# A change to a kernel

A Trainium2 kernel in Tile. Each change is traced through the code before it is run; then its result is given, and at the end why.

## The inputs

From the reference program:

~~~python
D_MODEL = 1024
BATCH = 1
SEQ = 1024
DEPTH = 1
ATTN_WIDTH = D_MODEL // 2
CONV_WIDTH = D_MODEL - ATTN_WIDTH
N_ATTN_HEADS = 4
ATTN_HEAD_DIM = ATTN_WIDTH // N_ATTN_HEADS // 2
CONV_GROUPS = 8
CONV_K = 3
D_FF = 2816
FFN_CONV_K = 3
Q_BLOCK = 128
LN_EPS = 1e-5
RMS_EPS = 1e-5
DEEPNORM_ALPHA = (2.0 * DEPTH) ** 0.25
DEEPNORM_BETA = (8.0 * DEPTH) ** -0.25
QK_COLS = N_ATTN_HEADS * 2 * ATTN_HEAD_DIM
IN_COLS = 2 * QK_COLS + ATTN_WIDTH + 3 * CONV_WIDTH
kernel_name = "hymba_diffattn_shortconv_convglu_deepnorm"
_drawn_inputs = setup_inputs
def setup_inputs(seed: int = 0) -> dict:
    key = jax.random.key(seed)
    ks = jax.random.split(key, 20)
    L = DEPTH
    x = jax.random.normal(ks[0], (BATCH, SEQ, D_MODEL), jnp.float32)
    col_scale = jnp.concatenate([
        jnp.ones((2 * QK_COLS,), jnp.float32),
        jnp.full((ATTN_WIDTH,), DEEPNORM_BETA, jnp.float32),
        jnp.ones((2 * CONV_WIDTH,), jnp.float32),
        jnp.full((CONV_WIDTH,), DEEPNORM_BETA, jnp.float32)])
    w_in = jax.random.normal(ks[1], (L, D_MODEL, IN_COLS), jnp.float32) * D_MODEL ** -0.5 * col_scale
    lambda_q1 = 0.1 * jax.random.normal(ks[2], (L, ATTN_HEAD_DIM), jnp.float32)
    lambda_k1 = 0.1 * jax.random.normal(ks[3], (L, ATTN_HEAD_DIM), jnp.float32)
    lambda_q2 = 0.1 * jax.random.normal(ks[4], (L, ATTN_HEAD_DIM), jnp.float32)
    lambda_k2 = 0.1 * jax.random.normal(ks[5], (L, ATTN_HEAD_DIM), jnp.float32)
    attn_norm_g = 1.0 + 0.02 * jax.random.normal(ks[6], (L, 2 * ATTN_HEAD_DIM), jnp.float32)
    conv_w = jax.random.normal(ks[7], (L, CONV_K, CONV_WIDTH), jnp.float32) * CONV_K ** -0.5
    w_out = jax.random.normal(ks[8], (L, D_MODEL, D_MODEL), jnp.float32) * D_MODEL ** -0.5 * DEEPNORM_BETA
    ln1_g = 1.0 + 0.02 * jax.random.normal(ks[9], (L, D_MODEL), jnp.float32)
    ln1_b = 0.02 * jax.random.normal(ks[10], (L, D_MODEL), jnp.float32)
    ffn_w_up = jax.random.normal(ks[11], (L, D_MODEL, 2 * D_FF), jnp.float32) * D_MODEL ** -0.5 * DEEPNORM_BETA
    ffn_conv_w = jax.random.normal(ks[12], (L, FFN_CONV_K, D_FF), jnp.float32) * FFN_CONV_K ** -0.5
    ffn_conv_b = 0.02 * jax.random.normal(ks[13], (L, D_FF), jnp.float32)
    ffn_w_down = jax.random.normal(ks[14], (L, D_FF, D_MODEL), jnp.float32) * D_FF ** -0.5 * DEEPNORM_BETA
    ln2_g = 1.0 + 0.02 * jax.random.normal(ks[15], (L, D_MODEL), jnp.float32)
    ln2_b = 0.02 * jax.random.normal(ks[16], (L, D_MODEL), jnp.float32)
    return {"x": x, "w_in": w_in, "lambda_q1": lambda_q1, "lambda_k1": lambda_k1,
            "lambda_q2": lambda_q2, "lambda_k2": lambda_k2, "attn_norm_g": attn_norm_g,
            "conv_w": conv_w, "w_out": w_out, "ln1_g": ln1_g, "ln1_b": ln1_b,
            "ffn_w_up": ffn_w_up, "ffn_conv_w": ffn_conv_w, "ffn_conv_b": ffn_conv_b,
            "ffn_w_down": ffn_w_down, "ln2_g": ln2_g, "ln2_b": ln2_b}
def setup_inputs(seed=0):
    import zlib
    import numpy as np
    out = dict(_drawn_inputs(seed))
    spreads = {}
    factors = {'lambda_k2': 6.639,
     'attn_norm_g': 22.299,
     'ln1_g': 7.709,
     'ln1_b': 8.021,
     'ffn_conv_b': 8.0,
     'ln2_g': 8.202,
     'ln2_b': 8.185}
    for name, (base, spread) in spreads.items():
        noise = np.random.default_rng([zlib.crc32(name.encode()), seed]).standard_normal(out[name].shape)
        drawn = base * np.exp(spread * noise) if base else spread * noise
        out[name] = __import__('jax').numpy.asarray(drawn.astype(out[name].dtype))
    for name, factor in factors.items():
        out[name] = (out[name] * factor).astype(out[name].dtype)
    return out
~~~

## The kernel

This version passes the check below.

~~~python
from contextlib import ExitStack
import concourse.bass as bass
import concourse.tile as tile
from concourse import mybir
from concourse.masks import make_identity
from concourse._compat import with_exitstack
F32 = mybir.dt.float32
F32R = mybir.dt.float32r
BF16 = mybir.dt.bfloat16
AF = mybir.ActivationFunctionType
ALU = mybir.AluOpType
AX = mybir.AxisListType
PSUM = bass.MemoryType.PSUM
P = 128
S = 1024
D = 1024
NT = S // P
NK = D // P
H = 4
DH = 64
FF = 2816
NF = FF // P
ALPHA = 2.0 ** 0.25
LAM_INIT = 0.8 - 0.6
EPS = 1e-5
QC = 256
NEG = -1e30
NKEEP = 3
NEARLY = 4
VORDER = (0, 4, 1, 5, 2, 6, 3, 7)
NWARM = 16
FIN = 5
OWED = (0, 1)
NTHIRD = 7
RMS_AT = [(c, 1) for c in range(4)]
K_ORDER = (4, 5, 0, 1, 2, 6, 7, 3)
OPS = ("11", "t1", "t2", "22", "t3", "21", "t4")
@with_exitstack
def layer_kernel(ctx: ExitStack, tc: tile.TileContext, x, xt, w_in, w_v, lam, vecs, w_out, ln, w_up, w_down, out):
    nc = tc.nc
    V, A, T, G = nc.vector, nc.scalar, nc.tensor, nc.gpsimd
    SQ = nc.sync
    def after(late, early):
        tc.add_manual_dep(late.ins, early.ins.name, mybir.DependencyInfo(
            mybir.DependencyClass.NoSync, mybir.DependencyReason.DATA), reason="order")
    def pool(name, stack=None, side=None, space=None, **kw):
        args = dict(name=name, bufs=1, reuse_waits="tile")
        if space is not None:
            args["space"] = space
        if side is not None:
            args["side"] = side
        return (stack or ctx).enter_context(tc.tile_pool(**args))
    def split(hi, lo, src, scale=None, eng=None):
        if scale is None:
            A.copy(hi, src)
            (eng or V).tensor_tensor(lo, src, hi.bitcast(F32), op=ALU.subtract)
        else:
            A.mul(hi, src, scale)
            V.scalar_tensor_tensor(lo, src, scale, hi.bitcast(F32), op0=ALU.mult, op1=ALU.subtract)
    def mm3(ps, lh, ll, rh, rl, first, last, **kw):
        T.matmul(ps, lh, rh, start=first, stop=False, **kw)
        T.matmul(ps, lh, rl, start=False, stop=False, **kw)
        T.matmul(ps, ll, rh, start=False, stop=last, **kw)
    def parts(ring, a, eng=None):
        v = ring.tile([P, 2, 4, P], F32R, name="a", tag="ring", bufs=RING[0])
        split(v[:, 0], v[:, 1], a, eng=eng)
        return v
    def block_product(ring, ps, a, ops, n, first, v=None):
        v = parts(ring, a) if v is None else v
        hi, lo = v[:, 0], v[:, 1]
        bh, bl = ops[n]
        for k in range(4):
            mm3(ps, hi[:, k, :], lo[:, k, :], bh[:, k, :], bl[:, k, :], first and k == 0, k == 3,
                skip_group_check=True)
    RING = [6]
    def flat(v):
        return v[:, :, :].rearrange("p a b -> p (a b)")
    def pair(ring, tp, wa, wb, ops, X, Z, Y, c11=None, c12=None, early=False, eng=V, ready=None, lean=False):
        a11, a12, a21, a22 = wa[:, 0:4, :], wa[:, 4:8, :], wb[:, 0:4, :], wb[:, 4:8, :]
        def tmp(n):
            return tp.tile([P, 4, P], F32, name=n, tag=n)
        if not early:
            block_product(ring, X, a11, ops, "11", True)
            p1 = flat(tmp("p1"))
            A.copy(p1, X)
        v1 = v2 = None
        if ready:
            v1, s2, v2 = ready
            s1 = None
        else:
            s1 = tmp("s1")
            eng.tensor_tensor(s1, a21, a22, op=ALU.add)
        block_product(ring, Z, s1, ops, "t1", True, v1)
        p5 = flat(tmp("p5"))
        A.copy(p5, Z)
        if not ready:
            s2 = s1 if lean else tmp("s2")
            eng.tensor_tensor(s2, s1, a11, op=ALU.subtract)
        block_product(ring, X, s2, ops, "t2", False, v2)
        u2 = flat(tmp("u2"))
        A.copy(u2, X)
        s4 = s2 if lean else tmp("s1")
        eng.tensor_tensor(s4, a12, s2, op=ALU.subtract)
        block_product(ring, Z, s4, ops, "22", False)
        c12 = u2 if c12 is None else c12
        V.tensor_tensor(c12, Z, u2, op=ALU.add)
        s3 = a21 if lean else tmp("s2")
        eng.tensor_tensor(s3, a11, a21, op=ALU.subtract)
        block_product(ring, X, s3, ops, "t3", False)
        V.tensor_tensor(p5, X, p5, op=ALU.add)
        if not early:
            Y = Z if Y is None else Y
            block_product(ring, Y, a12, ops, "21", True)
            c11 = p1 if c11 is None else c11
            V.tensor_tensor(c11, Y, p1, op=ALU.add)
        block_product(ring, X, a22, ops, "t4", False)
        return c11, c12, X, p5
    const = pool("const")
    dram = ctx.enter_context(tc.tile_pool(name="dram", bufs=1, space=bass.MemoryType.DRAM))
    act_d = dram.tile([NF, P, S], F32, name="act_d")
    h1_d = dram.tile([NT, P, D], F32, name="h1_d")
    v_d = dram.tile([2, P, H, NT, P], F32, name="v_d")
    cat_d = [[dram.tile([P, 512], F32, name=f"cat_d{k}_{c}") for c in range(2)] for k in range(8)]
    ident = const.tile([P, P], F32, name="ident")
    make_identity(nc, ident)
    identb = const.tile([P, P], BF16, name="identb")
    G.tensor_copy(identb, ident)
    mhalf = const.tile([P, 1], F32, name="mhalf")
    G.memset(mhalf, -0.5)
    epsc = const.tile([P, 1], F32, name="epsc")
    G.memset(epsc, EPS)
    ones = const.tile([P, P], F32R, name="ones")
    maskb = const.tile([P, P], BF16, name="maskb")
    G.memset(maskb, 0.0)
    G.affine_select(out=maskb, in_=maskb, pattern=[[-1, P]], compare_op=ALU.is_ge, fill=NEG,
                    base=0, channel_multiplier=1)
    G.memset(ones.bitcast(F32), 1.0 / P)
    xop_st, ab = ExitStack(), ExitStack()
    xop = {n: pool(f"xop_{n}", xop_st) for n in OPS}
    wraw = pool("wraw", side="right")
    xb = {n: [xop[n].tile([P, 4, 512], F32R, name=f"xb_{n}{c}", tag=f"xb_{n}{c}") for c in "hl"] for n in OPS}
    p_tr = pool("p_tr", ab, space=PSUM)
    p_pj = pool("p_pj", ab, space=PSUM)
    p_pv = pool("p_pv", ab, space=PSUM)
    st0 = ExitStack()
    ini = pool("ini", st0, side="right")
    p_in = pool("p_in", st0, space=PSUM, side="right")
    xpl = [pool(f"xs{i}", st0, side="right") for i in range(2)]
    xs = {t: xpl[i // 5].tile([P, NK, P], F32, name=f"xt{t}", tag="xt", bufs=(5, 3)[i // 5])
          for i, t in enumerate(VORDER)}
    wv = []
    NRAW = 3
    def load_wv(k0):
        raw = wraw.tile([P, 2, 512], F32, name=f"wv{k0}_r", tag="wr", bufs=NRAW)
        w_ = ini.tile([P, 2, 2, 512], F32R, name=f"wv{k0}_s", tag="wv", bufs=4)
        wv.extend((w_[:, 0, i, :], w_[:, 1, i, :]) for i in range(2))
        parts = ((0, 1), (1, 2)) if k0 == 0 else ((0, 2),)
        def load(i):
            a, b = parts[i]
            SQ.dma_start(raw[:, a:b, :], w_v[:, k0 + a:k0 + b, :])
            split(w_[:, 0, a:b, :], w_[:, 1, a:b, :], raw[:, a:b, :])
        return load
    def put(n, ts, v, eng=None):
        split(xb[n][0][:, :, ts], xb[n][1][:, :, ts], v, eng=eng)
    vparts = {}
    def x_operands(t, halves=(0, 1)):
        vp = vparts.get(t) or [None] * NK
        for i in halves:
            src = xs[t][:, 4 * i:4 * i + 4, :]
            ts = slice(t % 4 * P, (t % 4 + 1) * P)
            n = ("11", "21") if t < 4 else (None, "22")
            if n[i]:
                put(n[i], ts, src)
                vp[4 * i:4 * i + 4] = [[xb[n[i]][c][:, k, ts] for c in range(2)] for k in range(4)]
            else:
                b12 = ini.tile([P, 2, 4, P], F32R, name=f"b12_{t}", tag="b12", bufs=2)
                split(b12[:, 0], b12[:, 1], src)
                vp[4 * i:4 * i + 4] = [[b12[:, c, k, :] for c in range(2)] for k in range(4)]
        vparts[t] = vp
    def x_combine(t):
        ts = slice((t - 4) * P, (t - 3) * P)
        lo_, hi_ = xs[t][:, 0:4, :], xs[t][:, 4:8, :]
        b11, b21 = xs[t - 4][:, 0:4, :], xs[t - 4][:, 4:8, :]
        def tmp(n, a, b):
            v = ini.tile([P, 4, P], F32, name=n, tag=n if n in ("t1", "t2") else "t34", bufs=2)
            V.tensor_tensor(v, a, b, op=ALU.subtract)
            return v
        t1 = tmp("t1", lo_, b11)
        put("t1", ts, t1)
        t2 = tmp("t2", hi_, t1)
        put("t2", ts, t2)
        t3 = tmp("t3", hi_, lo_)
        put("t3", ts, t3)
        t4 = tmp("t4", b21, t2)
        put("t4", ts, t4)
    def v_mm(ps, t, k):
        xh, xl = vparts[t][k]
        mm3(ps, xh, xl, wv[k][0], wv[k][1], k == 0, k == NK - 1)
    def v_out(ps, t):
        vs = ini.tile([P, 2, 512], F32R, name=f"vs{t}", tag="vs", bufs=2)
        split(vs[:, 0, :], vs[:, 1, :], ps)
        for c in range(2):
            SQ.dma_start(v_d[c][:, :, t, :], vs[:, c, :].bitcast(F32).rearrange("p (h d) -> p h d", h=H))
    pv_ = {}
    def bank_of(t):
        pv_[t] = p_in.tile([P, 512], F32, name=f"vps{t}", tag="v", bufs=4)
    def load_x(t, halves=(0, 1)):
        for i in halves:
            SQ.dma_start(xs[t][:, 4 * i:4 * i + 4, :], xt[t][:, 4 * i:4 * i + 4, :])
    wt = p_tr.tile([P, 4, P], F32, name="wt", tag="tr", bufs=1)
    for i in range(NWARM):
        T.transpose(wt[:, i % 4, :], ident, ident)
    for t in (0, 4):
        bank_of(t)
    load0 = load_wv(0)
    load0(0)
    load_x(0, (0,))
    x_operands(0, (0,))
    load0(1)
    load_x(4, (0,))
    x_operands(4, (0,))
    load_wv(2)(0)
    load_x(0, (1,))
    load_x(4, (1,))
    x_operands(0, (1,))
    x_operands(4, (1,))
    load_wv(4)(0)
    load_wv(6)(0)
    for t in VORDER[2:]:
        SQ.dma_start(xs[t], xt[t])
    for k0 in (0, 1, 2, 4, 6):
        for t in (0, 4):
            for k in ((k0,) if k0 < 2 else (k0, k0 + 1)):
                v_mm(pv_[t], t, k)
    for t in (0, 4):
        v_out(pv_[t], t)
    x_operands(VORDER[2])
    for n, t in enumerate(VORDER[2:], 2):
        bank_of(t)
        if n + 1 < NT:
            x_operands(VORDER[n + 1])
        if n % 2 == 0:
            x_combine(VORDER[n - 1])
        elif n == NT - 1:
            x_combine(t)
        for k in range(NK):
            v_mm(pv_[t], t, k)
        v_out(pv_[t], t)
    cols = const.tile([P, vecs.shape[1]], F32, name="cols")
    SQ.dma_start(cols, vecs)
    fcw = lambda j, f: cols[:, j * NF + f:j * NF + f + 1]
    fcb = lambda f: cols[:, 66 + f:67 + f]
    cw = lambda j, c: cols[:, 88 + 4 * j + c:89 + 4 * j + c]
    gm = const.tile([P, 1], F32, name="gm")
    V.tensor_scalar(gm, cols[:, 100:101], -0.5 * (1.0 - LAM_INIT), None, op0=ALU.mult)
    gp = const.tile([P, 1], F32, name="gp")
    V.tensor_scalar(gp, cols[:, 100:101], 1.5 * (1.0 - LAM_INIT), None, op0=ALU.mult)
    lt = ini.tile([P, 4, DH], F32, name="lt")
    SQ.dma_start(lt, lam.rearrange("(o a) d -> o a d", o=1).broadcast_to([P, 4, DH]))
    lp = ini.tile([P, 2, DH], F32, name="lp")
    V.tensor_tensor(lp, lt[:, 0:4:2, :], lt[:, 1:4:2, :], op=ALU.mult)
    ls = const.tile([P, 2], F32, name="ls")
    V.reduce_sum(ls, lp, axis=AX.X)
    le = const.tile([P, 2], F32, name="le")
    A.activation(le, ls, AF.Exp)
    nlam = const.tile([P, 1], F32, name="nlam")
    V.tensor_tensor(nlam, le[:, 1:2], le[:, 0:1], op=ALU.subtract)
    V.tensor_scalar(nlam, nlam, -LAM_INIT, None, op0=ALU.add)
    st0.close()
    p_sc = pool("p_sc", ab, space=PSUM, side="right")
    qk = pool("qk", ab, side="right")
    at = pool("at", ab, side="right")
    wt_ = pool("wtmp", ab, side="right")
    wp = pool("wab", ab, side="right")
    uw = pool("uw", ab, side="right")
    kz = pool("kz", ab, side="right")
    def wpair(f0, f1, src, pl, tags, bufs):
        res = []
        for f, tag, b in zip((f0, f1), tags, bufs):
            w = pl.tile([P, NK, P], F32, name=f"w{f}", tag=tag, bufs=b)
            SQ.dma_start(w, src[f])
            res.append(w)
        return res
    def project(b0, b1, c11=None, c12=None):
        wa, wb = wpair(b0, b1, w_in, wraw, ("wr", "wr"), (NRAW, NRAW))
        X = p_pj.tile([P, 512], F32, name=f"X{b0}", tag="pj", bufs=2)
        Z = p_pj.tile([P, 512], F32, name=f"Z{b0}", tag="pj", bufs=2)
        return pair(wp, wt_, wa, wb, xb, X, Z, None, c11, c12, lean=True)
    RING[0] = 4
    c0, c1 = slice(0, 512), slice(512, 1024)
    klo = []
    for m in range(2):
        kl = kz.tile([P, S], F32R, name=f"klo{m}", tag=f"klo{m}")
        G.memset(kl[(1 - m) * DH:(2 - m) * DH].bitcast(F32), 0.0)
        klo.append(kl)
    rms, post = [], []
    def normalise(h, c, osb):
        sq = at.tile([P, QC], F32, name="sq", tag="sq")
        V.tensor_tensor(sq, osb, osb, op=ALU.mult)
        sqh = at.tile([P, QC], F32R, name="sqh", tag="sqh")
        sql = at.tile([P, QC], F32R, name="sql", tag="sql")
        split(sqh, sql, sq)
        mq = p_pv.tile([P, 512], F32, name="mq", tag="pv", bufs=1)
        T.matmul(mq[:, :QC], ones, sqh, start=True, stop=False)
        T.matmul(mq[:, :QC], ones, sql, start=False, stop=True)
        me = at.tile([P, QC], F32, name="me", tag="sq")
        A.activation(me, mq[:, :QC], AF.Identity, bias=epsc)
        y = at.tile([P, QC], F32, name="y", tag="sql")
        A.activation(y, me, AF.Ln)
        A.activation(y, y, AF.Exp, scale=-0.5)
        G.tensor_tensor(me, me, y, op=ALU.mult)
        G.tensor_tensor(me, me, y, op=ALU.mult)
        G.tensor_scalar(me, me, gm, gp, op0=ALU.mult, op1=ALU.add)
        G.tensor_tensor(y, y, me, op=ALU.mult)
        G.tensor_tensor(osb, y, osb, op=ALU.mult)
        SQ.dma_start(cat_d[h][c // 2][:, c % 2 * QC:(c % 2 + 1) * QC], osb)
    def attention(h):
        q2 = [qk.tile([P, S], F32R, name=f"q{m}_{h}", tag=f"q{m}") for m in range(2)]
        k2 = [qk.tile([P, S], F32R, name=f"k{m}_{h}", tag=f"k{m}") for m in range(2)]
        def put_q(cs, v):
            for m in range(2):
                a_, b_ = slice(m * DH, (m + 1) * DH), slice((1 - m) * DH, (2 - m) * DH)
                A.mul(q2[m][a_, cs], v[a_], DH ** -0.5)
                V.scalar_tensor_tensor(q2[m][b_, cs], v[a_], DH ** -0.5, q2[m][a_, cs].bitcast(F32),
                                       op0=ALU.mult, op1=ALU.subtract)
        def put_k(cs, v):
            for m in range(2):
                a_, b_ = slice(m * DH, (m + 1) * DH), slice((1 - m) * DH, (2 - m) * DH)
                A.copy(k2[m][a_, cs], v[a_])
                A.copy(k2[m][b_, cs], v[a_])
                V.tensor_tensor(klo[m][a_, cs], v[a_], k2[m][a_, cs].bitcast(F32), op=ALU.subtract)
        qa, qb, ka, kb = project(h, H + h)
        put_k(c1, kb)
        put_q(c1, qb)
        put_q(c0, qa)
        put_k(c0, ka)
        vhl = at.tile([P, 2, NT, P], F32R, name=f"vhl{h}", tag="vhl")
        for c in range(2):
            SQ.dma_start(vhl[:, c].bitcast(F32), v_d[c][:, h])
        vh, vl = vhl[:, 0], vhl[:, 1]
        def spread(c, qi, pm, pa):
            i, nkb = 2 * c + qi, 2 * c + 2
            for j0 in range(0, i + 1, 4):
                nj = min(4, i + 1 - j0)
                tp = p_tr.tile([P, 4, P], F32, name="tp", tag="tr", bufs=1)
                for j in range(nj):
                    T.transpose(tp[:, j, :], pm[0][:, (j0 + j) * P:(j0 + j + 1) * P], ident)
                g = pa[j0 // 4]
                split(g[:, 0, 0:nj, qi * P:(qi + 1) * P], g[:, 1, 0:nj, qi * P:(qi + 1) * P], tp[:, :nj, :])
            if qi == 0:
                return
            o = p_pv.tile([P, 512], F32, name="o", tag="pv", bufs=1)
            for j in range(nkb):
                qs = slice(P if j == nkb - 1 else 0, QC)
                mm3(o[:, qs], vh[:, j, :], vl[:, j, :], pa[j // 4][:, 0, j % 4, qs], pa[j // 4][:, 1, j % 4, qs],
                    j == 0, j == nkb - 1, skip_group_check=True)
            osb = at.tile([P, QC], F32, name="osb", tag="osb")
            A.copy(osb, o[:, :QC])
            rms.append(lambda: normalise(h, c, osb))
        for c in range(S // QC):
            nkb = 2 * c + 2
            pa = [at.tile([P, 2, 4, QC], F32R, name=f"pa{h}_{c}_{g}", tag="pa", bufs=2) for g in range((nkb + 3) // 4)]
            for qi in range(2):
                i = 2 * c + qi
                n = (i + 1) * P
                qs = slice(i * P, (i + 1) * P)
                if post:
                    post.pop(0)()
                nm = at.tile([P, 2], F32, name="nm", tag="nm", bufs=3)
                sm = at.tile([P, 2], F32, name="sm", tag="sm", bufs=3)
                pm = []
                for m in range(2):
                    if i >= 4 or m == 0:
                        sc_ = p_sc.tile([P, S], F32, name="sc", tag="sc", bufs=2)
                    sc = sc_[:, m * 512:] if i < 4 else sc_
                    for b0 in range(0, n, 512):
                        b1 = min(n, b0 + 512)
                        bs = slice(b0, max(b1, b0 + 256))
                        T.matmul(sc[:, bs], q2[m][:, qs], k2[m][:, bs], start=True, stop=False)
                        T.matmul(sc[:, bs], q2[m][:, qs], klo[m][:, bs], start=False, stop=b1 < n)
                    T.matmul(sc[:, qs], identb, maskb, start=False, stop=True)
                    V.tensor_reduce(nm[:, m:m + 1], sc[:, :n], axis=AX.X, op=ALU.max, negate=True)
                    if i >= 4 or m == 0:
                        pt_ = at.tile([P, S], F32, name=f"p{m}", tag="p", bufs=3)
                    pt = pt_[:, m * 512:] if i < 4 else pt_
                    A.activation(pt[:, :n], sc[:, :n], AF.Exp, bias=nm[:, m:m + 1], accum_out=sm[:, m:m + 1])
                    pm.append(pt)
                if rms and (c, qi) in RMS_AT:
                    rms.pop(0)()
                rc = at.tile([P, 2], F32, name="rc", tag="rc", bufs=3)
                V.reciprocal(rc, sm)
                cc = at.tile([P, 1], F32, name="cc", tag="cc", bufs=3)
                V.tensor_tensor(cc, rc[:, 1:2], nlam, op=ALU.mult)
                A.mul(pm[0][:, :n], pm[0][:, :n], rc[:, 0:1])
                V.scalar_tensor_tensor(pm[0][:, :n], pm[1][:, :n], cc, pm[0][:, :n],
                                       op0=ALU.mult, op1=ALU.add)
                post.append(lambda c=c, qi=qi, pm=pm, pa=pa: spread(c, qi, pm, pa))
    def convolve(j):
        w = uw.tile([P, S], F32, name=f"w{j}", tag="w")
        u = us[j]
        V.tensor_scalar(w, u[:, 2:S + 2], cw(2, j), None, op0=ALU.mult)
        V.scalar_tensor_tensor(w, u[:, 1:S + 1], cw(1, j), w, op0=ALU.mult, op1=ALU.add)
        V.scalar_tensor_tensor(w, u[:, 0:S], cw(0, j), w, op0=ALU.mult, op1=ALU.add)
        ws[j] = w
    def gate_out(j, halves):
        for cs, v in halves:
            V.tensor_tensor(ws[j][:, cs], v, ws[j][:, cs], op=ALU.mult)
            if j < 3 or cs is c1:
                SQ.dma_start(cat_d[4 + j][cs.start // 512], ws[j][:, cs])
    us, ws = {}, {}
    def new_u(j):
        us[j] = uw.tile([P, S + 2], F32, name=f"u{j}", tag="u")
        G.memset(us[j][:, 0:2], 0.0)
        return us[j][:, 2:514], us[j][:, 514:S + 2]
    def conv_1(j):
        ca, cb, va, vb = project(16 + j, 20 + j, *new_u(j))
        V.tensor_tensor(cb, vb, cb, op=ALU.mult)
        V.tensor_tensor(ca, va, ca, op=ALU.mult)
        convolve(j)
    def conv_2(j):
        ua, ub = new_u(j + 1)
        _, _, ba, bb = project(16 + j + 1, 12 + j, ua, ub)
        gate_out(j, ((c1, bb), (c0, ba)))
    def conv_3(j):
        va, vb, ba, bb = project(20 + j + 1, 12 + j + 1)
        ca, cb = us[j + 1][:, 2:514], us[j + 1][:, 514:S + 2]
        V.tensor_tensor(ca, va, ca, op=ALU.mult)
        V.tensor_tensor(cb, vb, cb, op=ALU.mult)
        convolve(j + 1)
        gate_out(j + 1, ((c0, ba), (c1, bb)))
    fill = [lambda f=f, j=j: f(j) for j in (0, 2) for f in (conv_1, conv_2, conv_3)]
    CONV = (fill[0:1], fill[1:3], fill[3:4], fill[4:6])
    nc.scalar.preload_act_table_set("natural_log_exp_and_others")
    for h in range(H):
        attention(h)
        for step in CONV[h] if h < H - 1 else [post.pop(0)] + CONV[h]:
            step()
        if post:
            post.pop(0)()
    rms.pop(0)()
    xop_st.close()
    RING[0] = 7
    p8_st, hop_st, cp_st, d_st = ExitStack(), ExitStack(), ExitStack(), ExitStack()
    e0 = pool("e0", p8_st)
    cat = {(0, 7): e0.tile([P, 2, 512], F32R, name="c0_7", tag="ring", bufs=RING[0])}
    split(cat[0, 7][:, 0], cat[0, 7][:, 1], ws[3][:, c0])
    ab.close()
    p8 = pool("p8", p8_st, space=PSUM)
    ew = pool("ew", p8_st, side="right")
    late_p = [pool(f"hop{n}", hop_st) for n in range(4)]
    hop = pool("hop", hop_st)
    gp = pool("gp", d_st)
    cc = pool("cc", cp_st, side="right")
    cx = pool("cx", cp_st, side="right")
    cp = pool("cp", cp_st, side="right")
    LATE_OPS = ("t2", "22", "t3", "t4")
    hb = {}
    def wtile(shape, name):
        n = nw[0] % 5
        nw[0] += 1
        if n < NRAW:
            return wraw.tile(shape, F32, name=name, tag="wr", bufs=NRAW)
        return ew.tile(shape, F32, name=name, tag="wg", bufs=5 - NRAW)
    nw = [0]
    def bank(name):
        return p8.tile([P, 512], F32, name=name, tag="b", bufs=8)
    def bcast_row(pl, i, name):
        tl = pl.tile([P, D], F32, name=name, tag=name)
        SQ.dma_start(tl, ln[i:i + 1, :].broadcast_to([P, D]))
        return tl
    def layer_norm(pl, r, dst, gt, bt):
        st = pl.tile([P, 2, 6], F32, name="st", tag="st", bufs=3)
        for i in range(2):
            V.bn_stats(st[:, i, :], r[:, i * 512:(i + 1) * 512])
        mv = pl.tile([P, 2], F32, name="mv", tag="mv", bufs=3)
        V.bn_aggr(mv, st)
        ve = pl.tile([P, 1], F32, name="ve", tag="ve", bufs=3)
        G.tensor_scalar(ve, mv[:, 1:2], EPS, None, op0=ALU.add)
        rs = pl.tile([P, 1], F32, name="rs", tag="rs", bufs=3)
        G.tensor_tensor(rs, ve, mhalf, op=ALU.pow)
        V.scalar_tensor_tensor(r, r, mv[:, 0:1], gt, op0=ALU.subtract, op1=ALU.mult)
        return V.scalar_tensor_tensor(dst, r, rs, bt, op0=ALU.mult, op1=ALU.add)
    def transposed(src, k0):
        ps = p8.tile([P, 4, P], F32, name="trp", tag="b", bufs=8)
        for j in range(4):
            T.transpose(ps[:, j, :], src[:, (k0 + j) * P:(k0 + j + 1) * P], ident)
        return ps
    def put(n, t, v):
        if n not in hb:
            pl = late_p[LATE_OPS.index(n)] if n in LATE_OPS else hop
            hb[n] = [pl.tile([P, 4, 512], F32R, name=f"hb_{n}{c}", tag=f"hb_{n}{c}") for c in "hl"]
        ts = slice(t % 4 * P, (t % 4 + 1) * P)
        split(hb[n][0][:, :, ts], hb[n][1][:, :, ts], v)
    wo = {}
    def weights(i):
        k = K_ORDER[i]
        raw = wtile([P, 2, 512], f"wo{k}_r")
        SQ.dma_start(raw, w_out[k * P:(k + 1) * P, :].rearrange("p (a b) -> p a b", a=2))
        w = late_p[i // 2].tile([P, 4, 512], F32R, name=f"wo{k}", tag=f"hb_{LATE_OPS[i // 2]}{'hl'[i % 2]}")
        split(w[:, 0:2], w[:, 2:4], raw)
        wo[k] = w
    def mixer(i, half):
        k = K_ORDER[i]
        if (half, k) in cat:
            return
        cr = cc.tile([P, 512], F32, name="cr", tag="cr", bufs=4)
        last_load[0] = SQ.dma_start(cr, cat_d[k][half])
        if i < NK - 1:
            c = e0.tile([P, 2, 512], F32R, name=f"c{half}_{k}", tag="ring", bufs=RING[0])
        else:
            c = cx.tile([P, 2, 512], F32R, name=f"c{half}_{k}", tag="c8")
        split(c[:, 0], c[:, 1], cr)
        cat[half, k] = c
    xr, acc, last_norm, last_load = {}, {}, [None], [None]
    def rows(t):
        xr[t] = cx.tile([P, D], F32, name=f"xr{t}", tag="xr", bufs=5)
        d = SQ.dma_start(xr[t], x[t * P:(t + 1) * P, :])
        if t < 2:
            after(d, last_load[0])
    def banks(t):
        acc[t] = [bank(f"op{t}_{d}") for d in range(2)]
    def mms(t, i):
        k = K_ORDER[i]
        c, w, ts = cat[t // 4, k], wo[k], slice(t % 4 * P, (t % 4 + 1) * P)
        for d in range(2):
            mm3(acc[t][d], c[:, 0, ts], c[:, 1, ts], w[:, d], w[:, 2 + d], i == 0, i == NK - 1)
    def norm(t):
        r = xr[t]
        for d in range(2):
            ds_ = slice(d * 512, (d + 1) * 512)
            V.scalar_tensor_tensor(r[:, ds_], r[:, ds_], ALPHA, acc[t][d], op0=ALU.mult, op1=ALU.add)
        last_norm[0] = layer_norm(cp, r, r, g1, b1)
        SQ.dma_start(h1_d[t], r)
    def first_half(t):
        put("11", t, transposed(xr[t], 0))
        put("21", t, transposed(xr[t], 4))
    diff = {}
    def old_rows(t):
        diff[t] = cx.tile([P, 512], F32, name=f"diff{t}", tag="diff", bufs=4)
        SQ.dma_start(diff[t], h1_d[t - 4][:, 0:512])
    def norm_diff(t):
        norm(t)
        V.tensor_tensor(diff[t], xr[t][:, 0:512], diff[t], op=ALU.subtract)
    def second_half(t):
        v = diff[t]
        put("t1", t, transposed(v, 0))
        V.tensor_tensor(v, xr[t][:, 512:D], v, op=ALU.subtract)
    def late(n, t):
        r = xr[t]
        if n == "t2":
            src = diff[t]
        elif n == "22":
            src = r[:, 512:D]
        elif n == "t3":
            src = r[:, 0:512]
            V.tensor_tensor(src, r[:, 512:D], src, op=ALU.subtract)
        else:
            src = cc.tile([P, 512], F32, name=f"b21_{t}", tag="cr", bufs=4)
            SQ.dma_start(src, h1_d[t - 4][:, 512:D])
            V.tensor_tensor(src, src, diff[t], op=ALU.subtract)
        put(n, t, transposed(src, 0))
    early, gates = {}, {}
    def wgate(f):
        w = wtile([P, NK, P], f"w{f}")
        d = SQ.dma_start(w, w_up[f])
        if f in (0, 1, 2, 3, NF):
            after(d, last_load[0])
        return w
    def gate_parts(f):
        w = wgate(f)
        gates[f] = w, parts(e0, w[:, 0:4, :]), parts(e0, w[:, 4:8, :])
    then = {(2, 2): [lambda: norm(1)], (2, 5): [lambda: first_half(0)], (3, 2): [lambda: first_half(1)],
            (3, 6): [lambda: first_half(2)], (4, 5): [lambda: first_half(3)], (7, 4): [lambda: gate_parts(0)],
            (7, 7): [lambda: gate_parts(1)]}
    for i in range(NK):
        then.setdefault((3, i), []).append(lambda i=i: mixer(i, 1))
    for t in range(4, NT - 1):
        then.setdefault((t + 1, 6), []).insert(0, lambda t=t: second_half(t))
    for t in range(2):
        banks(t)
    for i in range(NK):
        weights(i)
        mixer(i, 0)
        if i == 5:
            for t in range(2):
                rows(t)
            g1, b1 = bcast_row(cp, 0, "g1"), bcast_row(cp, 1, "b1")
        for t in range(2):
            mms(t, i)
    for t in range(2, NT):
        banks(t)
        rows(t)
        if t >= 4:
            old_rows(t)
        if t == 2:
            norm(0)
        elif t <= 4:
            norm(t - 1)
        else:
            norm_diff(t - 1)
        for i in range(NK):
            mms(t, i)
            for f in then.get((t, i), ()):
                f()
    def gate_half(f, second):
        if not second:
            X = bank(f"X{f}")
            block_product(e0, X, None, hb, "11", True, gates[f][1])
            p1 = gp.tile([P, 512], F32, name=f"p1_{f}", tag="p1", bufs=1)
            A.copy(p1, X)
            early[f] = [X, p1]
        else:
            X, p1 = early[f]
            Y = bank(f"Y{f}")
            block_product(e0, Y, None, hb, "21", True, gates[f][2])
            c11 = gp.tile([P, 512], F32, name=f"c11_{f}", tag="c11", bufs=NEARLY)
            V.tensor_tensor(c11, Y, p1, op=ALU.add)
            early[f] = gates[f][0], X, c11
    norm_diff(NT - 1)
    gate_half(0, False)
    gate_half(0, True)
    gate_parts(2)
    for t in (4, 5, 6):
        late("t2", t)
    gate_half(1, False)
    second_half(7)
    for t in (4, 5, 6):
        late("22", t)
    late("t2", 7)
    late("22", 7)
    gate_parts(3)
    gate_half(1, True)
    for t in (4, 5):
        late("t3", t)
    gate_half(2, False)
    for t in (6, 7):
        late("t3", t)
    wu0 = wgate(NF)
    s1 = gp.tile([P, 4, P], F32, name="s1_0", tag="s1", bufs=1)
    after(V.tensor_tensor(s1, wu0[:, 0:4, :], wu0[:, 4:8, :], op=ALU.add), last_norm[0])
    v1 = parts(e0, s1)
    gate_half(2, True)
    for t in (4, 5):
        late("t4", t)
    gate_half(3, False)
    for t in (6, 7):
        late("t4", t)
    V.tensor_tensor(s1, s1, early[0][0][:, 0:4, :], op=ALU.subtract)
    ready1 = v1, s1, parts(e0, s1)
    gate_half(3, True)
    cp_st.close()
    e1 = pool("e1", p8_st, side="right")
    dp = pool("dph", d_st)
    HK = NF // 2
    NTAIL, RT = 8, 5
    half1 = [NF - 3, NF - 2] + list(range(HK - 2))
    half2 = list(range(HK - 2, NF - 3)) + [NF - 1]
    def operand(src, which, i, tail=False, eng=None):
        if tail and not (which == "T" and i < HK - NTAIL + RT):
            v = ep.tile([P, 2, 512], F32R, name=f"{which}{i}", tag="ra", bufs=NF - NKEEP)
        else:
            v = e0.tile([P, 2, 512], F32R, name=f"{which}{i}", tag="ring", bufs=RING[0])
        split(v[:, 0, :], v[:, 1, :], src, eng=eng)
        return v
    act, b11, ready = [], [], []
    for f in range(NF):
        if f in early:
            wg, X, c11 = early[f]
        else:
            wg, X, c11 = wgate(f), bank(f"X{f}"), None
        wu = wu0
        if f:
            wu = e1.tile([P, NK, P], F32, name=f"w{NF + f}", tag="wu", bufs=2)
            SQ.dma_start(wu, w_up[NF + f])
        gs = dp.tile([P, S + 2], F32, name=f"gs{f}", tag="gs")
        G.memset(gs[:, 0:2], 0.0)
        if f in early:
            A.copy(gs[:, 2:514], c11)
        Z = bank(f"Z{f}")
        Y = None if f in early else bank(f"Y{f}")
        _, _, ua, ub = pair(e0, dp, wg, wu, hb, X, Z, Y, gs[:, 2:514], gs[:, 514:S + 2], f in early,
                            ready=None if f else ready1)
        if f == NF - 1:
            w2 = e1.tile([P, 2, 512], F32, name="b11_0", tag="wu", bufs=2)
            for i in range(2):
                w = w2[:, i, :]
                SQ.dma_start(w, w_down[half1[i] * P:(half1[i] + 1) * P, c0])
                b11.append(w)
                ready.append((operand(act[half1[i]][:, c0], "S", i), operand(w, "T", i)))
        t_ = dp.tile([P, S], F32, name=f"t{f}", tag="t")
        V.tensor_scalar(t_, gs[:, 2:S + 2], fcw(2, f), fcb(f), op0=ALU.mult, op1=ALU.add)
        V.scalar_tensor_tensor(t_, gs[:, 1:S + 1], fcw(1, f), t_, op0=ALU.mult, op1=ALU.add)
        V.scalar_tensor_tensor(t_, gs[:, 0:S], fcw(0, f), t_, op0=ALU.mult, op1=ALU.add)
        A.activation(t_, t_, AF.Silu)
        a_ = e1.tile([P, S], F32, name=f"act{f}", tag="act", bufs=NKEEP)
        V.tensor_tensor(a_[:, c0], ua, t_[:, c0], op=ALU.mult)
        V.tensor_tensor(a_[:, c1], ub, t_[:, c1], op=ALU.mult)
        if f < NF - NKEEP:
            SQ.dma_start(act_d[f], a_)
        act.append(a_)
    d_st.close()
    hop_st.close()
    e_st = ExitStack()
    ep = pool("eph", e_st)
    def wload(rows_, cols_, tag, also=None):
        res = []
        for k in rows_:
            if also:
                also(k)
            w = ep.tile([P, 512], F32, name=f"{tag}_{k}", tag=tag, bufs=len(rows_))
            SQ.dma_start(w, w_down[k * P:(k + 1) * P, cols_])
            res.append(w)
        return res
    def reload(k):
        if k < NF - NKEEP:
            act[k] = ep.tile([P, S], F32, name=f"ra{k}", tag="ra", bufs=NF - NKEEP)
            SQ.dma_start(act[k], act_d[k])
    def down(k, cols_, tag, bufs):
        w = ep.tile([P, 512], F32, name=f"{tag}_{k}", tag=tag, bufs=bufs)
        SQ.dma_start(w, w_down[k * P:(k + 1) * P, cols_])
        return w
    b12, b22 = [], []
    for i in range(HK + 4):
        if 2 <= i < HK:
            reload(half1[i])
            b11.append(down(half1[i], c0, "b11", HK - 2))
        if 2 <= i < HK + 2:
            reload(half2[i - 2])
            b12.append(down(half1[i - 2], c1, "b12", HK))
        if i >= 4:
            b22.append(down(half2[i - 4], c1, "b2", HK))
    a11, a21 = [act[k][:, c0] for k in half1], [act[k][:, c1] for k in half1]
    a12, a22 = [act[k][:, c0] for k in half2], [act[k][:, c1] for k in half2]
    def residual(half, cols_, tiles):
        for t in range(4):
            SQ.dma_start(tiles[t], h1_d[4 * half + t][:, cols_])
        return tiles
    def rtiles(name, tag, bufs):
        return [ep.tile([P, 512], F32, name=f"{name}_{t}", tag=tag, bufs=bufs) for t in range(4)]
    owed = []
    def mm_row(ps, op, t, first, last):
        s_, t_ = op
        ts = slice(t * P, (t + 1) * P)
        mm3(ps[t], s_[:, 0, ts], s_[:, 1, ts], t_[:, 0, :], t_[:, 1, :], first, last, skip_group_check=True)
    def product(ps, sa, tb, first, ntail=0, done=None, after={}, prompt=False):
        ops = []
        def mms(i, t):
            mm_row(ps, ops[i], t, first and i == 0, i == HK - 1)
            if i == HK - 1:
                if ntail or prompt:
                    done(t)
                else:
                    owed.append(lambda: done(t))
        for i in range(HK):
            tail = i >= HK - ntail
            ops.append((operand(sa(i), "S", i, tail), operand(tb(i), "T", i, tail)))
            if not tail:
                for t in range(4):
                    mms(i, t)
            if i in after:
                after[i]()
            if i in OWED:
                for _ in range(2):
                    if owed:
                        owed.pop(0)()
        for t in range(4):
            for i in range(HK - ntail, HK):
                mms(i, t)
    def add(x_, y_, op, out=None):
        if out is None:
            out = ep.tile([P, 512], F32, name="tm", tag="r", bufs=4)
        V.tensor_tensor(out, x_, y_, op=op)
        return out
    st = [e1.tile([P, 2, 6], F32, name=f"st2_{t}", tag="st2", bufs=NT) for t in range(NT)]
    def first_add(r, ps):
        return lambda t: V.scalar_tensor_tensor(r[t], r[t], ALPHA, ps[t], op0=ALU.mult, op1=ALU.add)
    def finish(t, r0, r1):
        mv = e1.tile([P, 2], F32, name="mv", tag="mv", bufs=3)
        V.bn_aggr(mv, st[t])
        ve = e1.tile([P, 1], F32, name="ve", tag="ve", bufs=3)
        G.tensor_scalar(ve, mv[:, 1:2], EPS, None, op0=ALU.add)
        rs = e1.tile([P, 1], F32, name="rs", tag="rs", bufs=3)
        G.tensor_tensor(rs, ve, mhalf, op=ALU.pow)
        for r, g, c in ((r0, g2[0], c0), (r1, g2[1], c1)):
            V.scalar_tensor_tensor(r, r, mv[:, 0:1], g, op0=ALU.subtract, op1=ALU.mult)
        for r, bb, c in ((r0, b2[0], c0), (r1, b2[1], c1)):
            V.scalar_tensor_tensor(r, r, rs, bb, op0=ALU.mult, op1=ALU.add)
            SQ.dma_start(out[t * P:(t + 1) * P, c], r)
    X = [bank(f"dx{t}") for t in range(4)]
    Z = [bank(f"dz{t}") for t in range(4)]
    rw = [wtile([P, 2, 512], f"rw{t}") for t in range(4)]
    r11 = residual(0, c0, [r[:, 0, :] for r in rw])
    r22 = residual(1, c1, [r[:, 1, :] for r in rw])
    def thirds(i):
        add(a11[i], a21[i], ALU.subtract, a21[i])
        add(a22[i], a21[i], ALU.subtract, a11[i])
        add(b22[i], b12[i], ALU.subtract, b12[i])
        add(b12[i], b11[i], ALU.add, b11[i])
    for j in range(HK + 2):
        if j < HK:
            op = ready.pop(0) if ready else (operand(a11[j], "S", j), operand(b11[j], "T", j))
            for t in range(4):
                mm_row(X, op, t, j == 0, j == HK - 1)
        if j >= 2:
            i = j - 2
            op = (operand(add(a21[i], a22[i], ALU.add), "S", i),
                  operand(add(b12[i], b11[i], ALU.subtract), "T", i))
            for t in range(4):
                mm_row(Z, op, t, i == 0, i == HK - 1)
            if j >= HK:
                for t in (0, 1) if j == HK else (2, 3):
                    first_add(r11, X)(t)
        if 3 <= j < NTHIRD + 3:
            thirds(j - 3)
    for t in range(4):
        owed.append(lambda t=t: first_add(r22, Z)(t))
    r12 = residual(0, c1, rtiles("r12", "r", 4))
    product(X, lambda i: a11[i], lambda i: b11[i], False, done=first_add(r12, X),
            after={2 * i: (lambda i=i: thirds(NTHIRD + i)) for i in range(HK - NTHIRD)})
    def done_p3(t):
        V.tensor_tensor(r12[t], r12[t], Z[t], op=ALU.add)
        owed.append(lambda: V.bn_stats(st[t][:, 1, :], r12[t]))
    product(Z, lambda i: add(a12[i], a11[i], ALU.subtract, a11[i]), lambda i: b22[i], False, done=done_p3, prompt=True)
    rows2 = [wtile([P, 2, 512], "g2"),
             e1.tile([P, 2, 512], F32, name="b2", tag="wu", bufs=2)]
    for i in range(2):
        SQ.dma_start(rows2[i], ln[2 + i:3 + i, :].rearrange("o (a b) -> o a b", a=2).broadcast_to([P, 2, 512]))
    g2, b2 = [[v[:, a, :] for a in range(2)] for v in rows2]
    b21 = [down(k, c0, "b2", HK) for k in half2]
    def done_p2(t):
        V.tensor_tensor(r11[t], r11[t], Z[t], op=ALU.add)
        V.bn_stats(st[t][:, 0, :], r11[t])
    product(Z, lambda i: a12[i], lambda i: b21[i], True, done=done_p2)
    def done_p7(t):
        V.tensor_tensor(r22[t], r22[t], X[t], op=ALU.add)
        owed.append(lambda: V.bn_stats(st[4 + t][:, 1, :], r22[t]))
    product(X, lambda i: a21[i], lambda i: b12[i], False, done=done_p7, prompt=True,
            after={FIN + t: (lambda t=t: finish(t, r11[t], r12[t])) for t in range(4)})
    r21 = residual(1, c0, rtiles("r21", "b12", HK))
    def done_p4(t):
        first_add(r21, X)(t)
        V.bn_stats(st[4 + t][:, 0, :], r21[t])
        finish(4 + t, r21[t], r22[t])
    product(X, lambda i: a22[i], lambda i: add(b21[i], b11[i], ALU.subtract, b11[i]), False, NTAIL, done=done_p4)
    e_st.close()
    p8_st.close()
def kernel(**inputs):
    import numpy as _np
    import concourse.bacc as _bacc
    from concourse.bass_utils import run_bass_kernel_spmd as _run
    a = {n: _np.asarray(v)[0] for n, v in inputs.items()}
    w_in = a["w_in"]
    vecs = _np.concatenate([a["ffn_conv_w"].reshape(3 * NF, P), a["ffn_conv_b"].reshape(NF, P),
                            a["conv_w"].reshape(12, P), a["attn_norm_g"].reshape(1, P)])
    def column_blocks(w):
        return w.reshape(NK, P, -1, P).transpose(2, 1, 0, 3)
    ins = {
        "x": a["x"],
        "xt": a["x"].reshape(NT, P, NK, P).transpose(0, 3, 2, 1),
        "w_in": column_blocks(w_in),
        "w_v": w_in[:, 1024:1536].reshape(NK, P, 512).transpose(1, 0, 2),
        "lam": _np.stack([a["lambda_q1"], a["lambda_k1"], a["lambda_q2"], a["lambda_k2"]]),
        "vecs": vecs.T,
        "w_out": a["w_out"],
        "ln": _np.stack([a["ln1_g"], a["ln1_b"], a["ln2_g"], a["ln2_b"]]),
        "w_up": column_blocks(a["ffn_w_up"]),
        "w_down": a["ffn_w_down"],
    }
    nc = _bacc.Bacc("TRN2", target_bir_lowering=False, num_devices=1, dynamic_dma_scratch_size=1024)
    arrays, args = {}, []
    for name, v in ins.items():
        v = _np.ascontiguousarray(v)
        arrays[f"in_{name}"] = v
        args.append(nc.dram_tensor(f"in_{name}", v.shape, mybir.dt.from_np(v.dtype), kind="ExternalInput").ap())
    args.append(nc.dram_tensor("out_0_dram", (S, D), F32, kind="ExternalOutput").ap())
    with tile.TileContext(nc) as tc:
        layer_kernel(tc, *args)
    r = _run(nc, [arrays], core_ids=[0])
    return r.results[0]["out_0_dram"].reshape(1, S, D)
~~~

## The check

Each version is built for the chip and then run in the instruction-level simulator with its race detector on. The run must end, and the outputs must be finite and agree with the reference within bounds. A version can fail by a data race, a semaphore race, a deadlock, NaN or inf, wrong values, a read of memory that it has not written, or a refusal by the build. The simulator fills memory that was never written with NaN and refuses most reads of bytes that still belong to an earlier tile. Tile gives a tile its slot at its first write; tiles of one tag take their slots in the order in which the code first writes them, while other ready work may be reordered; a deadlock over slots is found when the kernel is built.

## Change 1, to the kernel above

~~~diff
--- before.py
+++ after.py
@@ -405,8 +405,7 @@
     def gate_out(j, halves):
         for cs, v in halves:
             V.tensor_tensor(ws[j][:, cs], v, ws[j][:, cs], op=ALU.mult)
-            if j < 3 or cs is c1:
-                SQ.dma_start(cat_d[4 + j][cs.start // 512], ws[j][:, cs])
+            SQ.dma_start(cat_d[4 + j][cs.start // 512], ws[j][:, cs])
     us, ws = {}, {}
     def new_u(j):
         us[j] = uw.tile([P, S + 2], F32, name=f"u{j}", tag="u")
@@ -442,8 +441,7 @@
     RING[0] = 7
     p8_st, hop_st, cp_st, d_st = ExitStack(), ExitStack(), ExitStack(), ExitStack()
     e0 = pool("e0", p8_st)
-    cat = {(0, 7): e0.tile([P, 2, 512], F32R, name="c0_7", tag="ring", bufs=RING[0])}
-    split(cat[0, 7][:, 0], cat[0, 7][:, 1], ws[3][:, c0])
+    cat = {}
     ab.close()
     p8 = pool("p8", p8_st, space=PSUM)
     ew = pool("ew", p8_st, side="right")
@@ -501,8 +499,6 @@
         wo[k] = w
     def mixer(i, half):
         k = K_ORDER[i]
-        if (half, k) in cat:
-            return
         cr = cc.tile([P, 512], F32, name="cr", tag="cr", bufs=4)
         last_load[0] = SQ.dma_start(cr, cat_d[k][half])
         if i < NK - 1:
~~~

### Trace

1. The hunks.
- Hunk 1, `gate_out`: the guard goes, so `ws[3][:, c0]` is also stored, to `cat_d[7][0]`. One more SQ DMA.
- Hunk 2: tile `c0_7` (pool `e0`, tag `ring`, bufs 7) and its `split` go; `cat = {}`.
- Hunk 3, `mixer`: the early return goes. `mixer(6, 0)` (`K_ORDER[6]` = 7) now loads a `cr` tile (bufs 4), sets `last_load[0]`, takes a `ring` tile and splits into it.

2. The new store. `conv_3(2)` calls `gate_out(3, ((c0, ba), (c1, bb)))`. With j = 3 and `c0.start // 512` = 0 the target is `cat_d[7][0]`, [128, 512] fp32, and the source slice has the same shape and dtype, so SQ needs no cast. The source is written by `V.tensor_tensor(ws[j][:, cs], v, ws[j][:, cs], op=ALU.mult)` on the line above, and nothing writes it afterwards. Can the store race the reload? The Trainium skill, "DMA: Bandwidth & Descriptors", warns that one queue does not order two DMAs. Here `cat_d` entries are tiles of the `dram` pool, so Tile tracks them and makes the load wait for the store's completion.

3. The removed split read `ws[3]` in pool `uw` before `ab.close()`. The new store reads it earlier in the code, also before the close, and counts as an accessor for the release. `e0` is still opened at the same line. The waits of `c0_7` itself, on `ws[3]` and on its slot, are lost.

4. Values. `cr` holds the same 512 columns, and `split(c[:, 0], c[:, 1], cr)` yields the same hi and lo parts. `mms(t, 6)` reads `cat[0, 7]` after `mixer(6, 0)` has set it in the same trip. i = 6 < NK − 1 selects the `ring` branch, tag size unchanged at 2 × 512 × 4 = 4096 bytes.

5. Ring slots, half 0. Does the seven-slot ring overflow? Before: `c0_7`, then k = 4, 5, 0, 1, 2, 6, seven tiles. After: k = 4, 5, 0, 1, 2, 6, 7, again seven. k = 3 goes to tag `c8` in `cx`. All seven stay live until `mms(3, i)`, and seven slots hold them.

6. Ring slots, half 1. `mixer(i, 1)` follows `mms(3, i)`, the last reader of `cat[0, K_ORDER[i]]`.
- i = 0: tile number 8 needs a slot. `c0_4`, now the oldest, is freed by `mms(3, 0)`, just above.
- i = 3: `c1_1` follows `mms(3, 3)`, which frees `c0_1`.
- i = 6: `c1_7` follows `mms(3, 6)`, which frees `c0_7`.
- i = 7: `c8` is freed by `mms(3, 7)`.
Release order now equals allocation order, so each wait points to an earlier instruction, whether slots rotate or come from a free list.

7. Later ring users. Half-1 tiles are allocated in the order 4, 5, 0, 1, 2, 6, 7 and freed by `mms(7, 0..6)`. `gate_parts(0)` at (7, 4) wants two slots with five freed. `gate_parts(1)` at (7, 7) brings the count to four of seven. `gate_parts(2)` follows `gate_half(0, True)`, making six taken with two already released. Each of these slot waits is on a reader written earlier.

8. Tag `cr`. Half 0 now takes eight tiles through four slots. Each is read only by its own `split` (ScalarE copy, VectorE subtract). Load 5 waits for split 1, load 7 (new) for split 3, load 8 for split 4. Those splits need ring slots, free by step 5, so the waits can be met.

9. SQ neighbours and manual edges. At i = 5, `rows(0)` and `rows(1)` take `after(d, last_load[0])` with the i = 5 load, which precedes the new one. `wgate` first runs at (7, 4), when `last_load[0]` is the load of `mixer(7, 1)`. The new load sits between the `weights(6)` and `weights(7)` loads. It waits on the store, which needs `conv_3(2)`, and on split 3. Can a later SQ instruction be needed for either? Both depend only on work written above the load, so a blocked queue clears.

10. Neighbours of the new split. On ScalarE and VectorE it stands after the split of `weights(6)` and before that of `weights(7)`. Both inputs of the subtract start at partition 0, and none is in PSUM. No new tag, pool or bank appears; `cat_d[7][0]` was already declared.

11. Weighing. No step reached a fault. Ring counts fit, slot waits point backward, and the values are the same bytes after a DRAM round trip. The riskiest new access is `SQ.dma_start(cr, cat_d[k][half])` for k = 7, half 0; the now unconditional `SQ.dma_start(cat_d[4 + j][cs.start // 512], ws[j][:, cs])` writes that whole tile first, under Tile's tracking. A slot deadlock from a reordered schedule is a remote possibility. The version is expected to pass.

Verdict before the run: it passes the check (chance of passing: 94 in 100).

### Result

The version passed the check.

## Why change 1 passed

A near version deadlocked:

~~~text
DeadlockException: Deadlock detected!
Tile cr_3815 (needed by I-3816, InstDMACopy from kernel.py::507) is waiting for a slot of tag 'cr' (without tag= or offset=, a tile's tag is its name) of pool 'cc' (bufs=4); all of that tag's slots are held by cr_3727, cr_3749, cr_3771, cr_3793.
If the tiles on a line above must be live at the same time, raise bufs= for their tag or give some of them another tag.
  line 879, in kernel: with tile.TileContext(nc) as tc:
~~~

From that version to this one:

~~~diff
--- before.py
+++ after.py
@@ -53,6 +53,6 @@
     def split(hi, lo, src, scale=None, eng=None):
         if scale is None:
-            return (A.copy(hi, src),
-                    (eng or V).tensor_tensor(lo, src, hi.bitcast(F32), op=ALU.subtract))
+            A.copy(hi, src)
+            (eng or V).tensor_tensor(lo, src, hi.bitcast(F32), op=ALU.subtract)
         else:
             A.mul(hi, src, scale)
@@ -406,6 +406,5 @@
         for cs, v in halves:
             V.tensor_tensor(ws[j][:, cs], v, ws[j][:, cs], op=ALU.mult)
-            if j < 3 or cs is c1:
-                SQ.dma_start(cat_d[4 + j][cs.start // 512], ws[j][:, cs])
+            SQ.dma_start(cat_d[4 + j][cs.start // 512], ws[j][:, cs])
     us, ws = {}, {}
     def new_u(j):
@@ -443,6 +442,5 @@
     p8_st, hop_st, cp_st, d_st = ExitStack(), ExitStack(), ExitStack(), ExitStack()
     e0 = pool("e0", p8_st)
-    cat = {(0, 7): e0.tile([P, 2, 512], F32R, name="c0_7", tag="ring", bufs=RING[0])}
-    split_7 = split(cat[0, 7][:, 0], cat[0, 7][:, 1], ws[3][:, c0])
+    cat = {}
     ab.close()
     p8 = pool("p8", p8_st, space=PSUM)
@@ -502,6 +500,4 @@
     def mixer(i, half):
         k = K_ORDER[i]
-        if (half, k) in cat:
-            return
         cr = cc.tile([P, 512], F32, name="cr", tag="cr", bufs=4)
         last_load[0] = SQ.dma_start(cr, cat_d[k][half])
@@ -510,8 +506,5 @@
         else:
             c = cx.tile([P, 2, 512], F32R, name=f"c{half}_{k}", tag="c8")
-        parts_ = split(c[:, 0], c[:, 1], cr)
-        if half == 0 and i < 4:
-            for a_, b_ in zip(split_7, parts_):
-                after(a_, b_)
+        split(c[:, 0], c[:, 1], cr)
         cat[half, k] = c
     xr, acc, last_norm, last_load = {}, {}, [None], [None]
~~~

The weak point is slot order in tag `ring` (pool `e0`, bufs 7). By the check's rule, tiles of one tag are first written in the order the code writes them. With `cat = {}`, half 0 writes `c0_4`, `c0_5`, `c0_0`, `c0_1`, `c0_2`, `c0_6`, `c0_7`, each after its own `cr` load, so every wait points backward. The new reload is ordered behind the unconditional `SQ.dma_start(cat_d[4 + j][cs.start // 512], ws[j][:, cs])` because `cat_d` holds pool tiles.

The near version kept `c0_7` as the first `ring` write and added `after(a_, b_)` for `half == 0 and i < 4`. That made the `split_7` instructions wait for four mixer splits, which by tag order could not write before `c0_7`. A `cr` tile is released only after its split reads it, so four stayed held. The message matches: `cr_3815` waits while `cr_3727`, `cr_3749`, `cr_3771`, `cr_3793` hold all four slots, likely those of i = 0 to 3. The message names only this symptom, not the cycle. The original kernel also wrote `c0_7` first, but had no such edge, so its split simply ran first. This version drops both the early tile and the edge. A chip run: not run.

The trace in hindsight. Steps 5 and 6 decided it: seven half-0 tiles in seven `ring` slots, and each wait pointing to an earlier instruction. Step 8 examined tag `cr`, the tag the near version stalled on, and tied its release to the splits obtaining `ring` slots. Step 2 rested on Tile tracking tiles of the `dram` pool, which the run with the race detector on bears out in the simulator. The pass settles step 11's remaining doubt: the build found no slot deadlock.

To carry over. When a change moves where a tile of a shared tag is first written, or adds a manual ordering edge, list that tag's first writes in code order and check that none waits on a later one. Then follow the staging tiles that those writes must release.
